# A change to a kernel

A Trainium2 kernel in Tile. Each change is traced through the code before it is run; then its result is given, and at the end why.

## The inputs

From the reference program:

~~~python
D_MODEL = 1024
BATCH = 1
SEQ = 512
DEPTH = 1
GLA_HEADS = 4
GLA_DK = 128
GLA_DV = 128
GLA_RANK = 16
GLA_TAU = 16.0
GLA_CHUNK = 64
CONV_CH = D_MODEL // 2
CONV_K = 3
SWA_Q_HEADS = 8
SWA_KV_HEADS = 2
SWA_HEAD_DIM = 64
SWA_WINDOW = 128
D_FF = 2816
FFN_CONV_K = 3
N_BRANCH = 3
EPS = 1e-6
MIX_SIZES = (
    GLA_HEADS * GLA_DK,
    GLA_HEADS * GLA_DK,
    GLA_HEADS * GLA_DV,
    GLA_HEADS * GLA_DV,
    GLA_RANK,
    CONV_CH,
    CONV_CH,
    CONV_CH,
    SWA_Q_HEADS * SWA_HEAD_DIM,
    SWA_KV_HEADS * SWA_HEAD_DIM,
    SWA_KV_HEADS * SWA_HEAD_DIM,
    N_BRANCH * D_MODEL,
)
D_IN_TOTAL = sum(MIX_SIZES)
kernel_name = 'hybrid_gla_shortconv_swa_sink_block'
_drawn_inputs = setup_inputs
def setup_inputs(seed: int = 0) -> dict:
    key = jax.random.key(seed)
    ks = jax.random.split(key, 17)
    f32 = jnp.float32
    def nrm(k, shape, scale):
        return jax.random.normal(k, shape, f32) * scale
    return {
        'x': nrm(ks[0], (BATCH, SEQ, D_MODEL), 1.0),
        'g_mix': 1.0 + nrm(ks[1], (DEPTH, D_MODEL), 0.02),
        'w_in': nrm(ks[2], (DEPTH, D_MODEL, D_IN_TOTAL), D_MODEL ** -0.5),
        'gla_w_alpha': nrm(ks[3], (DEPTH, GLA_RANK, GLA_HEADS * GLA_DK), GLA_RANK ** -0.5),
        'gla_b_alpha': nrm(ks[4], (DEPTH, GLA_HEADS * GLA_DK), 0.02),
        'gla_norm_g': 1.0 + nrm(ks[5], (DEPTH, GLA_HEADS * GLA_DV), 0.02),
        'conv_w': nrm(ks[6], (DEPTH, CONV_K, CONV_CH), CONV_K ** -0.5),
        'swa_sinks': nrm(ks[7], (DEPTH, SWA_Q_HEADS), 0.5),
        'w_gla_o': nrm(ks[8], (DEPTH, GLA_HEADS * GLA_DV, D_MODEL), (GLA_HEADS * GLA_DV) ** -0.5),
        'w_conv_o': nrm(ks[9], (DEPTH, CONV_CH, D_MODEL), CONV_CH ** -0.5),
        'w_swa_o': nrm(ks[10], (DEPTH, SWA_Q_HEADS * SWA_HEAD_DIM, D_MODEL), (SWA_Q_HEADS * SWA_HEAD_DIM) ** -0.5),
        'w_o': nrm(ks[11], (DEPTH, D_MODEL, D_MODEL), D_MODEL ** -0.5),
        'g_ffn': 1.0 + nrm(ks[12], (DEPTH, D_MODEL), 0.02),
        'w_up': nrm(ks[13], (DEPTH, D_MODEL, 2 * D_FF), D_MODEL ** -0.5),
        'ffn_conv_w': nrm(ks[14], (DEPTH, FFN_CONV_K, 2 * D_FF), FFN_CONV_K ** -0.5),
        'w_down': nrm(ks[15], (DEPTH, D_FF, D_MODEL), D_FF ** -0.5),
        'g_final': 1.0 + nrm(ks[16], (D_MODEL,), 0.02),
    }
def setup_inputs(seed=0):
    import zlib
    import numpy as np
    out = dict(_drawn_inputs(seed))
    spreads = {}
    factors = {'gla_b_alpha': 8.0,
     'gla_norm_g': 8.0,
     'swa_sinks': 34.157,
     'g_ffn': 4.452,
     'g_final': 8.157}
    for name, (base, spread) in spreads.items():
        noise = np.random.default_rng([zlib.crc32(name.encode()), seed]).standard_normal(out[name].shape)
        drawn = base * np.exp(spread * noise) if base else spread * noise
        out[name] = __import__('jax').numpy.asarray(drawn.astype(out[name].dtype))
    for name, factor in factors.items():
        out[name] = (out[name] * factor).astype(out[name].dtype)
    return out
~~~

## The kernel

This version passes the check below.

~~~python
from contextlib import ExitStack
import concourse.bass as bass
import concourse.tile as tile
from concourse import mybir
from concourse._compat import with_exitstack
F32 = mybir.dt.float32
F32R = mybir.dt.float32r
U32 = mybir.dt.uint32
AF = mybir.ActivationFunctionType
ALU = mybir.AluOpType
AX = mybir.AxisListType
P = 128
S = 512
D = 1024
NT = S // P
KT = D // P
GH = 4
SH = 8
DFF = 2816
NFF = DFF // P
EPS = 1e-6
NSLOT = 45
GAP = 5
NCONST = 7 * P
GQ, GK, GV, GR, GA = 0, 512, 1024, 1536, 2048
CX, CB, CC = 2064, 2576, 3088
SQ, SK, GT = 3600, 4112, 4368
@with_exitstack
def trunk(ctx, tc, x, g_mix, w_in, w_alpha, b_alpha, norm_g, conv_w, sinks, w_gla, w_conv, w_swa,
          w_o, g_ffn, w_up, fconv_w, w_down, g_final, consts, out):
    nc = tc.nc
    mm = nc.tensor.matmul
    pc = ctx.enter_context(tc.tile_pool(name="pc", bufs=1))
    pw = ctx.enter_context(tc.tile_pool(name="pw", bufs=2))
    ph = ctx.enter_context(tc.tile_pool(name="ph", bufs=1))
    ps = ctx.enter_context(tc.tile_pool(name="ps", bufs=8, space=bass.MemoryType.PSUM))
    small = ctx.enter_context(tc.tile_pool(name="small", bufs=4))
    def bank():
        return ps.tile([P, 512], F32, tag="b", name="bank")
    class W:
        def __init__(self):
            self.todo, self.raw, self.done, self.pieces = [], [], [], []
            self.after, self.hold = (), False
        def add(self, *loads, n=2048):
            self.todo.append((loads, n))
        def load(self):
            loads, n = self.todo[len(self.raw)]
            raw = pw.tile([P, 2048], F32, tag="raw", name="raw", bufs=3)
            for dst, src in loads:
                nc.sync.dma_start(out=dst(raw), in_=src)
            self.raw.append(raw)
        def prepare(self):
            i = len(self.done)
            n = self.todo[i][1]
            hi = pw.tile([P, 2048], F32R, tag="whi", name="whi")
            lo = pw.tile([P, 2048], F32R, tag="wlo", name="wlo")
            self.done.append((hi, lo))
            for c in range(0, n, 1024):
                self.pieces.append((i, slice(c, min(n, c + 1024))))
        def behind(self):
            stack = ExitStack()
            for ins in self.after:
                stack.enter_context(tc.issue_after(ins.ins))
            return stack
        def piece(self):
            if self.pieces and not self.hold:
                i, c = self.pieces.pop(0)
                (hi, lo), raw = self.done[i], self.raw[i]
                with self.behind():
                    nc.scalar.copy(out=hi[:, c], in_=raw[:, c])
                    nc.vector.tensor_sub(out=lo[:, c], in0=raw[:, c], in1=hi[:, c].bitcast(F32))
        def take(self, i):
            while len(self.raw) < min(i + 3, len(self.todo)):
                self.load()
            while len(self.done) < min(i + 2, len(self.todo)):
                self.prepare()
            while self.pieces and self.pieces[0][0] <= i:
                self.piece()
            return self.done[i]
    w = W()
    at = {}
    side = []
    def tick():
        w.piece()
        for task in list(side):
            if next(task, side) is side:
                side.remove(task)
    def drain():
        while side:
            tick()
    def block(name, *loads, n=2048):
        at[name] = len(w.todo)
        w.add(*loads, n=n)
    def cols(src, c0, c, k0=0, kt=KT):
        k = src[k0 * P:(k0 + kt) * P, c0:c0 + c].rearrange("(k p) c -> p k c", p=P)
        return (lambda raw: raw[:, :kt * c].rearrange("p (k c) -> p k c", c=c)), k
    for i in range(2):
        for nm, c0 in (("gq", GQ), ("gk", GK)):
            block(f"{nm}{i}", *(
                ((lambda raw, j=j: raw[:, 1024 * j:1024 * j + 1024].rearrange("p (k c) -> p k c", c=P)),
                 w_in[:, c0 + j * P:c0 + j * P + P].rearrange("(k p) c -> p k c", p=P)) for j in range(2)
            ) if nm + str(i) == "gq0" else (cols(w_in, c0 + 256 * i, 256),))
    for i in range(2):
        block(f"gv{i}", cols(w_in, GV, 512, 4 * i, 4))
    for i in range(2):
        loads = []
        for two in range(2):
            c0 = SQ + two * 256 + i * 128
            for t in range(2):
                loads.append((
                    lambda raw, two=two, t=t: raw.rearrange("p (k t w x) -> p k t w x", k=KT, t=2, w=2)[:, :, t, two, :],
                    w_in[:, c0 + t * 64:c0 + t * 64 + 64].rearrange("(k p) x -> p k x", p=P),
                ))
        block(f"sq{i}", *loads)
    block("skv", cols(w_in, SK, 256))
    for i in range(2):
        for nm, c0 in (("cx", CX), ("cc", CC), ("cb", CB)):
            block(f"{nm}{i}", cols(w_in, c0 + 256 * i, 256))
    for i in range(2):
        block(f"gr{i}", cols(w_in, GR, 512, 4 * i, 4))
    for j in range(4):
        for b in range(3):
            block(f"gt{j}{b}", cols(w_in, GT + b * D + 256 * j, 256))
        block(
            f"ya{j}",
            (lambda raw: raw[:, :1024].rearrange("p (k c) -> p k c", c=256),
             w_gla[:, 256 * j:256 * j + 256].rearrange("(k p) c -> p k c", p=P)),
            (lambda raw: raw[:, 1024:].rearrange("p (k c) -> p k c", c=256),
             w_conv[:, 256 * j:256 * j + 256].rearrange("(k p) c -> p k c", p=P)),
        )
        block(
            f"yb{j}",
            (lambda raw: raw[0:64, :1024].rearrange("p (k c) -> p k c", c=256),
             w_swa[0:256, 256 * j:256 * j + 256].rearrange("(k p) c -> p k c", p=64)),
            (lambda raw: raw[64:128, :1024].rearrange("p (k c) -> p k c", c=256),
             w_swa[256:512, 256 * j:256 * j + 256].rearrange("(k p) c -> p k c", p=64)),
            n=1024,
        )
    for c in range(2):
        for i in range(2):
            block(f"wo{c}{i}", cols(w_o, 512 * c, 512, 4 * i, 4))
    for i in range(NFF // 2):
        block(f"ug{i}", cols(w_up, 256 * i, 256))
        block(f"uu{i}", cols(w_up, DFF + 256 * i, 256))
    DOWN = [(0, 2)] + [(2 + 4 * i, 4) for i in range(5)]
    for c in range(2):
        for i, (k0, kt) in enumerate(DOWN):
            block(f"wd{c}{i}", cols(w_down, 512 * c, 512, k0, kt), n=512 * kt)
    def by_channel(acc, hi, lo, xh, xl, kt=KT, n=slice(0, S)):
        todo = []
        for k in range(kt):
            todo += [(hi(k), xh(k)), (hi(k), xl(k))]
        todo += [(lo(k), xh(k)) for k in range(kt)]
        for i, (a, b) in enumerate(todo):
            mm(acc[:, n], a, b[:, n], start=i == 0, stop=i == len(todo) - 1)
            if i % 12 == 11:
                tick()
    def by_token(acc, xh, xl, hi, lo, kt, start, stop):
        for k in range(kt):
            mm(acc, xh(k), hi(k), start=start and k == 0, stop=False)
            mm(acc, xl(k), hi(k), start=False, stop=False)
        for k in range(kt):
            mm(acc, xh(k), lo(k), start=False, stop=stop and k == kt - 1)
        tick()
    def split(hi, lo, src):
        nc.scalar.copy(out=hi, in_=src)
        nc.vector.tensor_sub(out=lo, in0=src, in1=hi.bitcast(F32))
    def rstd_of(ss, n, tag, log=False):
        shape = list(ss.shape)
        v = small.tile(shape, F32, tag=tag + "v", name="v")
        r = small.tile(shape, F32, tag=tag + "r", name="r")
        t = small.tile(shape, F32, tag=tag + "t", name="t")
        nc.vector.tensor_scalar(out=v, in0=ss, scalar1=1.0 / n, scalar2=EPS, op0=ALU.mult, op1=ALU.add)
        if log:
            nc.scalar.activation(out=t, in_=v, func=AF.Ln)
            nc.scalar.activation(out=r, in_=t, func=AF.Exp, scale=-0.5)
        else:
            nc.scalar.activation(out=t, in_=v, func=AF.Sqrt)
            nc.vector.reciprocal(out=r, in_=t)
        u = small.tile(shape, F32, tag=tag + "u", name="u")
        nc.vector.tensor_mul(out=u, in0=r, in1=r)
        nc.vector.tensor_mul(out=u, in0=u, in1=v)
        nc.vector.tensor_scalar(out=u, in0=u, scalar1=-0.5, scalar2=1.5, op0=ALU.mult, op1=ALU.add)
        nc.vector.tensor_mul(out=r, in0=r, in1=u)
        return r
    def rstd_1(ss, e, n, tag, log=False):
        v = small.tile([P, 1], F32, tag=tag + "v", name="v")
        r = small.tile([P, 1], F32, tag=tag + "r", name="r")
        t = small.tile([P, 1], F32, tag=tag + "t", name="t")
        if log:
            nc.scalar.activation(out=t, in_=ss, func=AF.Ln, scale=1.0 / n, bias=e[0])
            rstd_1.last = nc.scalar.activation(out=r, in_=t, func=AF.Exp, scale=-0.5)
        else:
            nc.scalar.activation(out=t, in_=ss, func=AF.Sqrt, scale=1.0 / n, bias=e[0])
            nc.vector.reciprocal(out=r, in_=t)
        nc.vector.tensor_scalar(out=v, in0=ss, scalar1=-0.5 / n, scalar2=e[1], op0=ALU.mult, op1=ALU.add)
        nc.vector.tensor_scalar(out=v, in0=v, scalar1=r, scalar2=r, op0=ALU.mult, op1=ALU.mult)
        nc.vector.tensor_scalar(out=r, in0=v, scalar1=1.5, scalar2=r, op0=ALU.add, op1=ALU.mult)
        return r
    def rstd_part(ss, n, tag):
        e = small.tile([P, 2], F32, tag=tag + "e", name="e")
        nc.vector.tensor_scalar(out=e[:, 0:1], in0=ss, scalar1=1.0 / n, scalar2=EPS, op0=ALU.mult, op1=ALU.add)
        nc.vector.tensor_scalar_mul(e[:, 1:2], e[:, 0:1], -0.5)
        return e[:, 0:1], e[:, 1:2]
    zero = pc.tile([P, 256], F32, name="zero")
    nc.vector.memset(zero, 0.0)
    idle = bank()
    def warm(n):
        for _ in range(n):
            mm(idle[:, 0:256], zero[:, 0:P], zero, start=True, stop=True)
    warm(6)
    cm_S = ExitStack()
    pS = cm_S.enter_context(tc.tile_pool(name="pS", bufs=NSLOT, side="right"))
    cm_U = ExitStack()
    pU = cm_U.enter_context(tc.tile_pool(name="pU", bufs=1))
    def slot(dt=F32, name="s"):
        return pS.tile([P, 512], dt, tag="s", name=name)
    epsc = pc.tile([P, 2], F32, name="epsc")
    nc.vector.memset(epsc[:, 0:1], EPS)
    nc.vector.memset(epsc[:, 1:2], -0.5 * EPS)
    nc.scalar.preload_act_table_set("natural_log_exp_and_others")
    cst = pc.tile([P, NCONST], F32, name="cst")
    nc.sync.dma_start(out=cst[:, 0:128], in_=consts[:, 0:128])
    ident, tri, mask, dist, after, after_t, upto_t = (cst[:, i * P:(i + 1) * P] for i in range(7))
    hs = [ph.tile([P, D], F32, name=f"h{t}") for t in range(NT)]
    rows = pc.tile([64, 3, P], F32, name="rows")
    grow = pc.tile([8, P], F32, name="grow")
    def load_x(t):
        nc.sync.dma_start(out=hs[t], in_=x[t * P:(t + 1) * P, :])
    load_x(0)
    nc.sync.dma_start(out=grow, in_=g_mix.rearrange("(j p) -> j p", p=P))
    load_x(1)
    first, w.todo[0] = w.todo[0], (w.todo[0][0][:1], 2048)
    w.load()
    w.prepare()
    for t in (2, 3):
        load_x(t)
    for dst, src in first[0][1:]:
        nc.sync.dma_start(out=dst(w.raw[0]), in_=src)
    w.load()
    gaw_raw = slot(name="gaw_raw")[:, 0:128].rearrange("p (k c) -> p k c", c=16)
    nc.sync.dma_start(out=gaw_raw, in_=w_in[:, GA:GA + 16].rearrange("(k p) c -> p k c", p=P))
    wa_raw = slot(name="wa_raw")[0:96]
    for i in range(6):
        nc.sync.dma_start(out=wa_raw[16 * i:16 * i + 16], in_=w_alpha)
    ba = slot(name="ba")
    nc.sync.dma_start(out=ba, in_=b_alpha[None, :].to_broadcast([P, 512]))
    nc.sync.dma_start(out=cst[:, P:NCONST], in_=consts[:, P:NCONST])
    w.load()
    nc.sync.dma_start(out=rows[0:44], in_=fconv_w.rearrange("t (j p) -> j t p", p=P))
    nc.sync.dma_start(out=rows[44:48], in_=conv_w.rearrange("t (j p) -> j t p", p=P))
    ng = slot(name="ng")
    nc.sync.dma_start(out=ng, in_=norm_g[None, :].to_broadcast([P, 512]))
    sk = pc.tile([P, SH], F32, name="sk")
    nc.sync.dma_start(out=sk, in_=sinks[None, :].to_broadcast([P, SH]))
    uh = pU.tile([P, KT, S], F32R, name="uh")
    ul = pU.tile([P, KT, S], F32R, name="ul")
    def x_norm(t):
        a = [slot(name="xn") for _ in range(2)]
        sq = pS.tile([P, D], mybir.dt.bfloat16, tag="s", name="sq")
        ss = small.tile([P, 1], F32, tag="xss", name="ss")
        nc.scalar.activation(out=sq, in_=hs[t], func=AF.Square, accum_out=ss)
        r = rstd_1(ss, (epsc[:, 0:1], epsc[:, 1:2]), D, "x", log=True)
        for i in range(2):
            x_norm.last = nc.vector.tensor_scalar_mul(a[i], hs[t][:, 512 * i:512 * i + 512], r)
        return a
    def x_transpose(t, a, tps):
        for k in range(KT):
            c = 256 * (k // 4) + P * (t % 2)
            nc.tensor.transpose(tps[k % 4][:, c:c + P], a[k // 4][:, k % 4 * P:k % 4 * P + P], ident)
    def x_split(two, tps):
        c = slice(256 * two, 256 * two + 256)
        for k in range(KT):
            tp = tps[k % 4][:, k // 4 * 256:k // 4 * 256 + 256]
            hi = nc.scalar.activation(out=uh[:, k, c], in_=tp, func=AF.Copy, scale=gmix[:, k:k + 1])
            lo = nc.vector.scalar_tensor_tensor(out=ul[:, k, c], in0=tp, scalar=gmix[:, k:k + 1],
                                                in1=uh[:, k, c].bitcast(F32), op0=ALU.mult, op1=ALU.subtract)
        return hi, lo
    def uhk(k):
        return uh[:, k, :]
    def ulk(k):
        return ul[:, k, :]
    def a_tile(name, j, n=slice(0, S), acc=None, by_j=False):
        if by_j:
            hi, lo = (a.rearrange("p (j k c) -> p j k c", j=2, c=P)[:, j] for a in w.take(at[name]))
        else:
            hi, lo = (a.rearrange("p (k j c) -> p j k c", j=2, c=P)[:, j] for a in w.take(at[name]))
        acc = acc or bank()
        by_channel(acc, lambda k: hi[:, k, :], lambda k: lo[:, k, :], uhk, ulk, n=n)
        return acc
    def b_tiles(name):
        accs = [bank() for _ in range(NT)]
        for i in range(2):
            hi, lo = (a.rearrange("p (k c) -> p k c", c=512) for a in w.take(at[f"{name}{i}"]))
            for t in range(NT):
                tok = slice(t * P, (t + 1) * P)
                by_token(accs[t], lambda k: uh[:, 4 * i + k, tok], lambda k: ul[:, 4 * i + k, tok],
                         lambda k: hi[:, k, :], lambda k: lo[:, k, :], 4, i == 0, i == 1)
                if i:
                    yield t, accs[t]
    qs, ks = [None] * GH, [None] * GH
    def got_q(h, acc):
        qs[h] = slot(name="q")
        nc.scalar.activation(out=qs[h], in_=acc, func=AF.Copy, scale=float(P) ** -0.5)
    def got_k(h, acc):
        ks[h] = slot(name="k")
        nc.vector.tensor_copy(out=ks[h], in_=acc)
    gaws = [slot(F32R, name="gaw").rearrange("p (k c) -> p k c", c=P) for _ in range(2)]
    for gaw in gaws:
        nc.gpsimd.memset(gaw.bitcast(F32), 0.0)
    halves = [slice(0, 256), slice(256, 512)]
    pieces, w.pieces = w.pieces, []
    a0, a1 = x_norm(0), x_norm(1)
    tps = [bank() for _ in range(4)]
    x_transpose(0, a0, tps)
    cwp = bank()
    nc.tensor.transpose(cwp[:, 0:8], grow, ident[0:8, 0:8])
    gmix = pc.tile([P, 8], F32, name="gmix")
    nc.vector.tensor_copy(out=gmix, in_=cwp[:, 0:8])
    x_transpose(1, a1, tps)
    w.after = x_norm.last, rstd_1.last
    w.pieces = pieces[:1]
    w.piece()
    a2 = x_norm(2)
    w.after = x_split(0, tps)
    a3 = x_norm(3)
    acc0, acc1 = bank(), bank()
    tps = [bank() for _ in range(4)]
    w.hold = True
    a_tile("gq0", 0, halves[0], acc0, True)
    w.hold = False
    x_transpose(2, a2, tps)
    w.pieces = pieces[1:] + w.pieces
    w.piece()
    x_transpose(3, a3, tps)
    w.after = x_split(1, tps)
    a_tile("gq0", 1, halves[0], acc1, True)
    a_tile("gq0", 0, halves[1], acc0, True)
    got_q(0, acc0)
    a_tile("gq0", 1, halves[1], acc1, True)
    got_q(1, acc1)
    la = []
    def log_a():
        wa = slot(F32R, name="wa")[0:96]
        with w.behind():
            for j, gaw in enumerate(gaws):
                raw = gaw_raw[:, 4 * j:4 * j + 4]
                for i in range(3):
                    nc.scalar.copy(out=gaw[:, :, 32 * i:32 * i + 16], in_=raw)
                for i in range(3):
                    nc.vector.tensor_sub(out=gaw[:, :, 32 * i + 16:32 * i + 32], in0=raw,
                                         in1=gaw[:, :, 32 * i:32 * i + 16].bitcast(F32))
            nc.scalar.copy(out=wa, in_=wa_raw)
            nc.vector.tensor_sub(out=wa[64:96], in0=wa_raw[64:96], in1=wa[64:96].bitcast(F32))
        w.after = ()
        yield
        gap = bank()
        for k in range(KT):
            mm(gap, gaws[k // 4][:, k % 4, :], uh[:, k, :], start=k == 0, stop=False)
            mm(gap, gaws[k // 4][:, k % 4, :], ul[:, k, :], start=False, stop=k == KT - 1)
        gl = slot(F32R, name="gl")[0:96]
        nc.scalar.copy(out=gl, in_=gap[0:96])
        nc.vector.tensor_sub(out=gl[32:64], in0=gap[32:64], in1=gl[32:64].bitcast(F32))
        yield
        yield
        zs = []
        for t in range(NT):
            g = bank()
            mm(g, gl[:, t * P:(t + 1) * P], wa, start=True, stop=True)
            z = slot(name="z")
            nc.vector.tensor_add(out=z, in0=g, in1=ba)
            zs.append(z)
        yield
        es = []
        for z in zs:
            e = slot(name="e")
            nc.scalar.activation(out=e, in_=z, func=AF.Abs)
            nc.scalar.activation(out=e, in_=e, func=AF.Exp, scale=-1.0)
            nc.scalar.activation(out=e, in_=e, func=AF.Ln, bias=1.0)
            es.append(e)
            if len(es) == 2:
                yield
        yield
        for z, e in zip(zs, es):
            nc.vector.scalar_tensor_tensor(out=z, in0=z, scalar=0.0, in1=e, op0=ALU.min, op1=ALU.subtract)
            la.append(z)
    ATs, qIs, kTs, decs = [None] * GH, [None] * GH, [None] * GH, [None] * GH
    def factors(h):
        hc = slice(h * P, (h + 1) * P)
        ATs[h] = slot(name="AT")
        nc.gpsimd.memset(ATs[h], 0.0)
        while len(la) < NT:
            yield
        bps = bank()
        for t in range(NT):
            mm(bps[:, t * P:(t + 1) * P], la[t][:, hc], tri, start=True, stop=True)
        B = slot(name="B")
        nc.scalar.copy(out=B, in_=bps)
        yield
        B8 = B.rearrange("p (c i) -> p c i", i=64)
        B4 = B.rearrange("p (n i) -> p n i", i=128)
        d1, d2, d3 = slot(name="d1"), slot(name="d2"), slot(name="d3")
        v8 = d1.rearrange("p (c i) -> p c i", i=64)
        d24 = d2.rearrange("p (n i) -> p n i", i=128)
        d34 = d3.rearrange("p (n i) -> p n i", i=128)
        nc.gpsimd.tensor_sub(out=d24, in0=B4, in1=B4[:, :, 127:128].to_broadcast([P, 4, 128]))
        nc.vector.tensor_sub(out=v8, in0=B8, in1=B8[:, :, 31:32].to_broadcast([P, 8, 64]))
        nc.vector.tensor_sub(out=d34, in0=B4, in1=B4[:, :, 63:64].to_broadcast([P, 4, 128]))
        yield
        E2 = slot(name="E2")
        nc.scalar.activation(out=E2, in_=d1, func=AF.Exp, scale=-1.0)
        nc.scalar.activation(out=d1, in_=d1, func=AF.Exp)
        nc.scalar.activation(out=d34[:, :, 64:128], in_=d34[:, :, 64:128], func=AF.Exp)
        nc.scalar.activation(out=d34[:, :, 0:64], in_=d34[:, :, 0:64], func=AF.Exp, scale=-1.0)
        yield
        nc.scalar.activation(out=d2, in_=d2, func=AF.Exp, scale=-1.0)
        nc.scalar.activation(out=B, in_=B, func=AF.Exp)
        while qs[h] is None or ks[h] is None:
            yield
        q4 = qs[h].rearrange("p (n i) -> p n i", i=128)
        k4 = ks[h].rearrange("p (n i) -> p n i", i=128)
        nc.vector.tensor_mul(out=d1, in0=d1, in1=qs[h])
        nc.vector.tensor_mul(out=E2, in0=E2, in1=ks[h])
        nc.vector.tensor_mul(out=d34[:, :, 64:128], in0=d34[:, :, 64:128], in1=q4[:, :, 64:128])
        nc.vector.tensor_mul(out=d34[:, :, 0:64], in0=d34[:, :, 0:64], in1=k4[:, :, 0:64])
        yield
        decs[h] = small.tile([P, 4], F32, tag="dec", name="dec")
        nc.vector.tensor_copy(out=decs[h], in_=B4[:, :, 127])
        nc.gpsimd.tensor_mul(out=d2, in0=d2, in1=ks[h])
        nc.gpsimd.tensor_mul(out=B, in0=B, in1=qs[h])
        qIs[h] = B
        yield
        aps, xps = bank(), bank()
        for n in range(NT):
            c = slice(n * P, (n + 1) * P)
            mm(aps[:, c], E2[:, c], d1[:, c], start=True, stop=True)
        for n in range(NT):
            c = slice(n * P, (n + 1) * P)
            mm(xps[64 * (n % 2):64 * (n % 2) + 64, n // 2 * P:n // 2 * P + P], d3[:, n * P:n * P + 64], d3[:, c],
               start=True, stop=True)
        yield
        AT4 = ATs[h].rearrange("p (n i) -> p n i", i=128)
        nc.vector.copy_predicated(AT4, mask.bitcast(U32)[:, None, :].to_broadcast([P, 4, P]),
                                  aps.rearrange("p (n i) -> p n i", i=128))
        for i in range(2):
            nc.scalar.copy(out=ATs[h][0:64].rearrange("p (m n i) -> p n m i", m=2, n=2)[:, i, :, 64:128],
                           in_=xps[64 * i:64 * i + 64, 0:256].rearrange("p (m i) -> p m i", m=2)[:, :, 64:128])
        kps = bank()
        for n in range(NT - 1):
            c = slice(n * P, (n + 1) * P)
            nc.tensor.transpose(kps[:, c], d2[:, c], ident)
        yield
        kTs[h] = slot(name="kT")
        nc.scalar.copy(out=kTs[h][:, 0:384], in_=kps[:, 0:384])
    side.append(log_a())
    tick()
    for j in range(2):
        side.append(factors(j))
    for j in range(2):
        got_k(j, a_tile("gk0", j))
    for j in range(2):
        side.append(factors(2 + j))
    for j in range(2):
        got_q(2 + j, a_tile("gq1", j))
    for j in range(2):
        got_k(2 + j, a_tile("gk1", j))
    cwp = bank()
    for t in range(3):
        nc.tensor.transpose(cwp[:, 64 * t:64 * t + 48], rows[0:48, t, :], ident[0:48, 0:48])
    cw = pc.tile([P, 3, 48], F32, name="cw")
    nc.vector.tensor_copy(out=cw, in_=cwp[:, 0:192].rearrange("p (t j) -> p t j", t=3)[:, :, 0:48])
    vs = []
    for t, acc in b_tiles("gv"):
        v = slot(name="v")
        nc.scalar.copy(out=v, in_=acc)
        vs.append(v)
    Os = [None] * NT
    def normed(n, O):
        sq = slot(name="osq")
        nc.scalar.activation(out=sq, in_=O, func=AF.Square)
        yield
        ss = small.tile([P, GH], F32, tag="oss", name="oss")
        nc.vector.reduce_sum(ss, sq.rearrange("p (h v) -> p h v", h=GH), axis=AX.X)
        r = rstd_of(ss, P, "o", log=True)
        yield
        O4 = O.rearrange("p (h v) -> p h v", h=GH)
        nc.vector.tensor_mul(out=O4, in0=O4, in1=r[:, :, None].to_broadcast([P, GH, P]))
        nc.gpsimd.tensor_mul(out=O, in0=O, in1=ng)
        Os[n] = O
    def states():
        while None in kTs:
            yield
        St = None
        for n in range(NT):
            c = slice(n * P, (n + 1) * P)
            ops = bank()
            for h in range(GH):
                hc = slice(h * P, (h + 1) * P)
                mm(ops[:, hc], ATs[h][:, c], vs[n][:, hc], start=True, stop=n == 0)
                if n:
                    mm(ops[:, hc], qIs[h][:, c], St[:, hc], start=False, stop=True)
            if n < NT - 1:
                sps = bank()
                for h in range(GH):
                    hc = slice(h * P, (h + 1) * P)
                    mm(sps[:, hc], kTs[h][:, c], vs[n][:, hc], start=True, stop=True)
            yield
            if n < NT - 1:
                Sn = slot(name="St")
                if n == 0:
                    nc.vector.tensor_copy(out=Sn, in_=sps)
                else:
                    for h in range(GH):
                        hc = slice(h * P, (h + 1) * P)
                        nc.vector.scalar_tensor_tensor(out=Sn[:, hc], in0=St[:, hc], scalar=decs[h][:, n:n + 1],
                                                       in1=sps[:, hc], op0=ALU.mult, op1=ALU.add)
                St = Sn
            O = slot(name="O")
            nc.scalar.copy(out=O, in_=ops)
            side.append(normed(n, O))
            yield
    side.append(states())
    lower, upper = slice(0, 64), slice(64, 128)
    sqs = [None] * SH
    for t in range(4):
        acc = a_tile(f"sq{t // 2}", t % 2)
        for g, (a, b) in enumerate(((lower, upper), (upper, lower))):
            q = slot(F32R, name="sq")
            nc.scalar.activation(out=q[a], in_=acc[a], func=AF.Copy, scale=0.125)
            nc.vector.scalar_tensor_tensor(out=q[b], in0=acc[a], scalar=0.125, in1=q[a].bitcast(F32),
                                           op0=ALU.mult, op1=ALU.subtract)
            sqs[4 * g + t] = q
    acc = a_tile("skv", 0)
    skh, skl = [slot(F32R, name="skh") for _ in range(2)], slot(F32R, name="skl")
    for g, (a, b) in enumerate(((lower, upper), (upper, lower))):
        for c in (a, b):
            nc.scalar.copy(out=skh[g][c], in_=acc[a])
        nc.vector.tensor_sub(out=skl[a], in0=acc[a], in1=skh[g][a].bitcast(F32))
    acc = a_tile("skv", 1)
    svT = slot(name="svT")
    nc.vector.tensor_copy(out=svT, in_=acc)
    bias = [slot(name="bias") for _ in range(2)]
    for h in range(SH):
        nc.gpsimd.tensor_scalar_mul(bias[h // 4][:, h % 4 * P:h % 4 * P + P], dist, 2.0 ** -(h + 1))
    osh = [slot(F32R, name="osh") for _ in range(4)]
    osl = [slot(F32R, name="osl") for _ in range(4)]
    sv = slot(name="sv")
    def values():
        vps = bank()
        for t in range(NT):
            c = slice(t * P, (t + 1) * P)
            nc.tensor.transpose(vps[:, c], svT[:, c], ident)
        yield
        nc.vector.tensor_copy(out=sv, in_=vps)
    none = pc.tile([P, P], F32, name="none")
    nc.gpsimd.memset(none, -1e30)
    def window(n):
        c = slice(n * P, (n + 1) * P)
        kc = slice(n * P - P, n * P + P) if n else slice(0, 256)
        cur = slice(P, 2 * P) if n else slice(0, P)
        mx = small.tile([P, SH], F32, tag="mx", name="mx")
        sb = [None] * SH
        def scores(pr):
            sps = [bank() for _ in range(2)]
            for i in range(2):
                for g in range(2):
                    rg = slice(64 * g, 64 * g + 64)
                    q = sqs[4 * g + 2 * pr + i]
                    s_ = sps[g][:, 256 * i:256 * i + 256]
                    mm(s_, q[:, c], skh[g][:, kc], start=True, stop=False)
                    mm(s_, q[rg, c], skl[rg, kc], start=False, stop=True)
            return sps
        def biased(pr, sps):
            for g in range(2):
                s = slot(name="sc")[:, 0:256].rearrange("p (i j) -> p i j", i=2)
                ps2 = sps[g].rearrange("p (i j) -> p i j", i=2)
                nc.scalar.copy(out=s, in_=ps2[:, :, cur])
                nc.vector.copy_predicated(s, after.bitcast(U32)[:, None, :].to_broadcast([P, 2, P]),
                                          ps2[:, :, 0:P] if n else none[:, None, :].to_broadcast([P, 2, P]))
                for i in range(2):
                    h = 4 * g + 2 * pr + i
                    nc.vector.tensor_tensor_reduce(out=s[:, i, :], in0=s[:, i, :],
                                                   in1=bias[g][:, h % 4 * P:h % 4 * P + P], scale=1.0, scalar=-3e38,
                                                   op0=ALU.add, op1=ALU.max, accum_out=mx[:, h:h + 1])
                    sb[h] = s[:, i, :]
        s0 = scores(0)
        yield
        s1 = scores(1)
        biased(0, s0)
        yield
        biased(1, s1)
        nm = small.tile([P, SH], F32, tag="nm", name="nm")
        nc.vector.tensor_max(out=mx, in0=mx, in1=sk)
        nc.vector.tensor_scalar_mul(nm, mx, -1.0)
        es = small.tile([P, SH], F32, tag="es", name="es")
        nc.vector.tensor_add(out=es, in0=sk, in1=nm)
        yield
        nc.scalar.activation(out=es, in_=es, func=AF.Exp)
        rs = small.tile([P, SH], F32, tag="rs", name="rs")
        for h in range(SH):
            nc.scalar.activation(out=sb[h], in_=sb[h], func=AF.Exp, bias=nm[:, h:h + 1], accum_out=rs[:, h:h + 1])
        yield
        yield
        nc.vector.tensor_add(out=rs, in0=rs, in1=es)
        nc.vector.reciprocal(out=rs, in_=rs)
        for h in range(SH):
            nc.vector.tensor_scalar_mul(sb[h], sb[h], rs[:, h:h + 1])
        yield
        kts = range(0 if n else 1, 2)
        pts, pps = {}, []
        for g in range(2):
            pps.append(bank())
            for i in range(4):
                nc.tensor.transpose(pps[g][:, i * P:(i + 1) * P], sb[4 * g + i], ident)
        yield
        for kt in kts:
            for g in range(2):
                pts[kt, g] = slot(name="pt")
                nc.vector.tensor_mul(out=pts[kt, g].rearrange("p (i q) -> p i q", i=4),
                                     in0=pps[g].rearrange("p (i q) -> p i q", i=4),
                                     in1=(upto_t if kt else after_t)[:, None, :].to_broadcast([P, 4, P]))
        yield
        ops = bank()
        for kt in kts:
            for g in range(2):
                t = n - 1 + kt
                mm(ops[64 * g:64 * g + 64, :], sv[:, t * P + 64 * g:t * P + 64 * g + 64], pts[kt, g],
                   start=kt == kts[0], stop=kt == 1)
        yield
        for i in range(4):
            split(osh[i][:, c], osl[i][:, c], ops[:, i * P:(i + 1) * P])
    def windows():
        for n in range(NT):
            side.append(window(n))
            for _ in range(GAP):
                yield
    side.append(values())
    side.append(windows())
    def conv3(acc, cwj, name):
        y = slot2(name=name)
        nc.scalar.activation(out=y, in_=acc, func=AF.Copy, scale=cw[:, 2, cwj:cwj + 1])
        nc.vector.scalar_tensor_tensor(out=y[:, 1:], in0=acc[:, :S - 1], scalar=cw[:, 1, cwj:cwj + 1],
                                       in1=y[:, 1:], op0=ALU.mult, op1=ALU.add)
        nc.vector.scalar_tensor_tensor(out=y[:, 2:], in0=acc[:, :S - 2], scalar=cw[:, 0, cwj:cwj + 1],
                                       in1=y[:, 2:], op0=ALU.mult, op1=ALU.add)
        return y
    slot2 = slot
    och, ocl = [], []
    for i in range(2):
        xs_ = []
        for j in range(2):
            acc = a_tile(f"cx{i}", j)
            a = slot(name="cx")
            nc.scalar.copy(out=a, in_=acc)
            xs_.append(a)
        ys = []
        for j in range(2):
            acc = a_tile(f"cc{i}", j)
            nc.vector.tensor_mul(out=xs_[j], in0=acc, in1=xs_[j])
            ys.append(conv3(xs_[j], 44 + 2 * i + j, "cy"))
        for j in range(2):
            acc = a_tile(f"cb{i}", j)
            nc.vector.tensor_mul(out=ys[j], in0=acc, in1=ys[j])
            hi, lo = slot(F32R, name="och"), slot(F32R, name="ocl")
            split(hi, lo, ys[j])
            och.append(hi)
            ocl.append(lo)
    ogh = [slot(F32R, name="ogh") for _ in range(4)]
    ogl = [slot(F32R, name="ogl") for _ in range(4)]
    def gated(t, acc):
        c = slice(t * P, (t + 1) * P)
        s = slot(name="sg")
        nc.scalar.activation(out=s, in_=acc, func=AF.Sigmoid)
        nc.vector.tensor_mul(out=s, in0=acc, in1=s)
        nc.vector.tensor_mul(out=s, in0=s, in1=Os[t])
        yield
        yield
        tp = bank()
        for h in range(GH):
            nc.tensor.transpose(tp[:, h * P:(h + 1) * P], s[:, h * P:(h + 1) * P], ident)
        yield
        for h in range(GH):
            split(ogh[h][:, c], ogl[h][:, c], tp[:, h * P:(h + 1) * P])
    for t, acc in b_tiles("gr"):
        side.append(gated(t, acc))
    mh, ml = [], []
    for j in range(4):
        gts = []
        for b in range(3):
            for i in range(2):
                acc = a_tile(f"gt{j}{b}", i)
                g = slot(name="g")
                nc.scalar.activation(out=g, in_=acc, func=AF.Sigmoid)
                gts.append(g)
        assert not side
        ya = [a.rearrange("p (b k c) -> p b k c", b=2, c=256) for a in w.take(at[f"ya{j}"])]
        for b, (xh, xl) in enumerate(((ogh, ogl), (och, ocl), (osh, osl))):
            if b == 2:
                yb = [a[:, :1024].rearrange("p (k c) -> p k c", c=256) for a in w.take(at[f"yb{j}"])]
            hi, lo = (ya[0][:, b], ya[1][:, b]) if b < 2 else yb
            for i in range(2):
                c = slice(i * P, (i + 1) * P)
                acc = bank()
                by_channel(acc, lambda k: hi[:, k, c], lambda k: lo[:, k, c], lambda k: xh[k], lambda k: xl[k], 4)
                g = gts[2 * b + i]
                nc.vector.tensor_mul(out=g, in0=acc, in1=g)
                m = gts[i]
                if b == 1:
                    nc.gpsimd.tensor_add(out=m, in0=m, in1=g)
                if b == 2:
                    nc.vector.tensor_add(out=m, in0=m, in1=g)
                    hi_, lo_ = slot(F32R, name="mh"), slot(F32R, name="ml")
                    split(hi_, lo_, m)
                    mh.append(hi_)
                    ml.append(lo_)
    cm_U.close()
    pU = cm_U.enter_context(tc.tile_pool(name="pU2", bufs=1))
    uh = pU.tile([P, KT, S], F32R, name="uh2")
    ul = pU.tile([P, KT, S], F32R, name="ul2")
    gf = [slot(name="gf") for _ in range(2)]
    for i in range(2):
        nc.gpsimd.dma_start(out=gf[i], in_=g_ffn[None, 512 * i:512 * i + 512].to_broadcast([P, 512]))
    he = []
    hss = [small.tile([P, 2], F32, tag="hss", name="hss") for _ in range(NT)]
    def add_to_h(t, c, acc, ss, sq):
        cc = slice(512 * c, 512 * c + 512)
        nc.vector.tensor_add(out=hs[t][:, cc], in0=acc, in1=hs[t][:, cc])
        nc.scalar.activation(out=sq, in_=hs[t][:, cc], func=AF.Square, accum_out=ss[:, c:c + 1])
    def h_norm(t):
        r = rstd_1(hss[t][:, 1:2], he[t], D, "h")
        a = [slot(name="hn") for _ in range(2)]
        for i in range(2):
            nc.vector.scalar_tensor_tensor(out=a[i], in0=hs[t][:, 512 * i:512 * i + 512], scalar=r,
                                           in1=gf[i], op0=ALU.mult, op1=ALU.mult)
        return a
    def h_split(t, a):
        for i in range(2):
            tp = bank()
            for k in range(4):
                nc.tensor.transpose(tp[:, k * P:(k + 1) * P], a[i][:, k * P:(k + 1) * P], ident)
            tp4 = tp.rearrange("p (k t) -> p k t", k=4)
            c = slice(t * P, (t + 1) * P)
            split(uh[:, 4 * i:4 * i + 4, c], ul[:, 4 * i:4 * i + 4, c], tp4)
    def wo_part(accs, c, i, t):
        hi, lo = (a.rearrange("p (k c) -> p k c", c=512) for a in w.take(at[f"wo{c}{i}"]))
        tok = slice(t * P, (t + 1) * P)
        by_token(accs[t], lambda k: mh[4 * i + k][:, tok], lambda k: ml[4 * i + k][:, tok],
                 lambda k: hi[:, k, :], lambda k: lo[:, k, :], 4, i == 0, i == 1)
    accs = [bank() for _ in range(NT)]
    for i in range(2):
        for t in range(NT):
            wo_part(accs, 0, i, t)
            if i:
                add_to_h(t, 0, accs[t], hss[t], slot(name="hsq"))
                he.append(rstd_part(hss[t][:, 0:1], D, "h"))
    accs = [bank() for _ in range(NT)]
    hn = []
    for two in range(2):
        for i in range(2):
            for t in (2 * two, 2 * two + 1):
                wo_part(accs, 1, i, t)
                if i:
                    add_to_h(t, 1, accs[t], hss[t], slot(name="hsq"))
                    hn.append(h_norm(t))
                elif two:
                    h_split(t - 2, hn[t - 2])
    first3 = [("ug0", 0), ("ug0", 1), ("uu0", 0)]
    early = []
    for i, (name, j) in enumerate(first3):
        early.append(a_tile(name, j, halves[0]))
        if i:
            h_split(1 + i, hn[1 + i])
    cm_S.close()
    cm_F = ExitStack()
    pF = cm_F.enter_context(tc.tile_pool(name="pF", bufs=1, side="right"))
    def slot2(name="s"):
        return pF.tile([P, 512], F32, tag="t", name=name, bufs=22)
    gf = pF.tile([P, D], F32, name="gf")
    nc.gpsimd.dma_start(out=gf, in_=g_final[None, :].to_broadcast([P, D]))
    def up_tile(name, j):
        if early and (name, j) in first3:
            return a_tile(name, j, halves[1], early.pop(0))
        return a_tile(name, j)
    prods = []
    xs = [None] * len(DOWN)
    def split_prods(i):
        k0, kt = DOWN[i]
        xs[i] = [[], []]
        for k in range(kt):
            for part, name in zip(xs[i], ("xh", "xl")):
                part.append(pF.tile([P, 512], F32R, tag="t", name=name, bufs=22))
            split(xs[i][0][k], xs[i][1][k], prods[k0 + k])
            yield
    for i in range(NFF // 2):
        gs = []
        if i == NFF // 2 - 1:
            side.append(split_prods(0))
        for j in range(2):
            y = conv3(up_tile(f"ug{i}", j), 2 * i + j, "yg")
            nc.scalar.activation(out=y, in_=y, func=AF.Silu)
            gs.append(y)
        for j in range(2):
            y = conv3(up_tile(f"uu{i}", j), NFF + 2 * i + j, "yu")
            p = pF.tile([P, 512], F32, name=f"p{2 * i + j}")
            nc.vector.tensor_mul(out=p, in0=y, in1=gs[j])
            prods.append(p)
    ss2 = [small.tile([P, 2], F32, tag="fss", name="fss") for _ in range(NT)]
    def down_part(accs, c, i, t):
        kt = DOWN[i][1]
        hi, lo = (a[:, :512 * kt].rearrange("p (k c) -> p k c", c=512) for a in w.take(at[f"wd{c}{i}"]))
        tok = slice(t * P, (t + 1) * P)
        by_token(accs[t], lambda k: xs[i][0][k][:, tok], lambda k: xs[i][1][k][:, tok],
                 lambda k: hi[:, k, :], lambda k: lo[:, k, :], kt, i == 0, i == len(DOWN) - 1)
    last = len(DOWN) - 1
    fe = []
    for c in range(2):
        accs = [bank() for _ in range(NT)]
        for i in range(last + 1 if c == 0 else last - 1):
            drain()
            side.append(split_prods((i + 1) % len(DOWN)))
            for t in range(NT):
                down_part(accs, c, i, t)
                if i == last:
                    add_to_h(t, 0, accs[t], ss2[t], slot2(name="fsq"))
                    fe.append(rstd_part(ss2[t][:, 0:1], D, "f"))
                    nc.gpsimd.tensor_mul(out=hs[t][:, 0:512], in0=hs[t][:, 0:512], in1=gf[:, 0:512])
    drain()
    side.append(split_prods(last))
    for two in range(2):
        for i in (last - 1, last):
            for t in (2 * two, 2 * two + 1):
                down_part(accs, 1, i, t)
                if i == last:
                    add_to_h(t, 1, accs[t], ss2[t], slot2(name="fsq"))
                    r = rstd_1(ss2[t][:, 1:2], fe[t], D, "f")
                    nc.scalar.activation(out=hs[t][:, 0:512], in_=hs[t][:, 0:512], func=AF.Copy, scale=r)
                    nc.vector.scalar_tensor_tensor(out=hs[t][:, 512:], in0=hs[t][:, 512:], scalar=r,
                                                   in1=gf[:, 512:], op0=ALU.mult, op1=ALU.mult)
                    nc.sync.dma_start(out=out[t * P:(t + 1) * P, :], in_=hs[t])
            drain()
    cm_F.close()
    cm_U.close()
_INS = ["x", "g_mix", "w_in", "gla_w_alpha", "gla_b_alpha", "gla_norm_g", "conv_w", "swa_sinks", "w_gla_o",
        "w_conv_o", "w_swa_o", "w_o", "g_ffn", "w_up", "ffn_conv_w", "w_down", "g_final"]
def _constants():
    import numpy as np
    i = np.arange(P)
    ident = np.eye(P, dtype=np.float32)
    tri = np.where(i[:, None] <= i[None, :], np.float32(1 / 16), np.float32(0))
    same = (i[:, None] // 64) == (i[None, :] // 64)
    mask = ((i[:, None] <= i[None, :]) & same).astype(np.float32)
    dist = -((i[:, None] - i[None, :]) % P).astype(np.float32)
    after = (i[None, :] > i[:, None]).astype(np.float32)
    return np.concatenate([ident, tri, mask, dist, after, after.T, 1 - after.T], axis=1).astype(np.float32)
def kernel(**inputs):
    import numpy as np
    import concourse.bacc as bacc
    from concourse.bass_utils import run_bass_kernel_spmd
    nc = bacc.Bacc("TRN2", target_bir_lowering=False, num_devices=1)
    arrays, args = {}, []
    for name in _INS + ["consts"]:
        if name == "consts":
            a = _constants()
        else:
            a = np.ascontiguousarray(inputs[name])
            if name != "g_final":
                a = a[0]
        arrays[f"in_{name}"] = a
        args.append(nc.dram_tensor(f"in_{name}", a.shape, mybir.dt.from_np(a.dtype), kind="ExternalInput").ap())
    out = nc.dram_tensor("out", (S, D), F32, kind="ExternalOutput").ap()
    with tile.TileContext(nc, schedule_with_timeline_sim=True) as tc:
        trunk(tc, *args, out)
    r = run_bass_kernel_spmd(nc, [arrays], core_ids=[0])
    return r.results[0]["out"].reshape(1, S, D)
~~~

## The check

Each version is built for the chip and then run in the instruction-level simulator with its race detector on. The run must end, and the outputs must be finite and agree with the reference within bounds. A version can fail by a data race, a semaphore race, a deadlock, NaN or inf, wrong values, a read of memory that it has not written, or a refusal by the build. The simulator fills memory that was never written with NaN and refuses most reads of bytes that still belong to an earlier tile. Tile gives a tile its slot at its first write; tiles of one tag take their slots in the order in which the code first writes them, while other ready work may be reordered; a deadlock over slots is found when the kernel is built.

## Change 1, to the kernel above

~~~diff
--- before.py
+++ after.py
@@ -103,15 +103,7 @@
     for i in range(2):
         block(f"gv{i}", cols(w_in, GV, 512, 4 * i, 4))
     for i in range(2):
-        loads = []
-        for two in range(2):
-            c0 = SQ + two * 256 + i * 128
-            for t in range(2):
-                loads.append((
-                    lambda raw, two=two, t=t: raw.rearrange("p (k t w x) -> p k t w x", k=KT, t=2, w=2)[:, :, t, two, :],
-                    w_in[:, c0 + t * 64:c0 + t * 64 + 64].rearrange("(k p) x -> p k x", p=P),
-                ))
-        block(f"sq{i}", *loads)
+        block(f"sq{i}", cols(w_in, SQ + 256 * i, 256))
     block("skv", cols(w_in, SK, 256))
     for i in range(2):
         for nm, c0 in (("cx", CX), ("cc", CC), ("cb", CB)):
@@ -280,13 +272,13 @@
         return uh[:, k, :]
     def ulk(k):
         return ul[:, k, :]
-    def a_tile(name, j, n=slice(0, S), acc=None, by_j=False):
-        if by_j:
+    def a_tile(name, j, n=slice(0, S), acc=None):
+        if name == "gq0":
             hi, lo = (a.rearrange("p (j k c) -> p j k c", j=2, c=P)[:, j] for a in w.take(at[name]))
         else:
             hi, lo = (a.rearrange("p (k j c) -> p j k c", j=2, c=P)[:, j] for a in w.take(at[name]))
         acc = acc or bank()
-        by_channel(acc, lambda k: hi[:, k, :], lambda k: lo[:, k, :], uhk, ulk, n=n)
+        by_channel(acc, lambda k: hi[:, k], lambda k: lo[:, k], uhk, ulk, n=n)
         return acc
     def b_tiles(name):
         accs = [bank() for _ in range(NT)]
@@ -327,17 +319,17 @@
     acc0, acc1 = bank(), bank()
     tps = [bank() for _ in range(4)]
     w.hold = True
-    a_tile("gq0", 0, halves[0], acc0, True)
+    a_tile("gq0", 0, halves[0], acc0)
     w.hold = False
     x_transpose(2, a2, tps)
     w.pieces = pieces[1:] + w.pieces
     w.piece()
     x_transpose(3, a3, tps)
     w.after = x_split(1, tps)
-    a_tile("gq0", 1, halves[0], acc1, True)
-    a_tile("gq0", 0, halves[1], acc0, True)
+    a_tile("gq0", 1, halves[0], acc1)
+    a_tile("gq0", 0, halves[1], acc0)
     got_q(0, acc0)
-    a_tile("gq0", 1, halves[1], acc1, True)
+    a_tile("gq0", 1, halves[1], acc1)
     got_q(1, acc1)
     la = []
     def log_a():
@@ -521,21 +513,22 @@
             yield
     side.append(states())
     lower, upper = slice(0, 64), slice(64, 128)
-    sqs = [None] * SH
+    sqs = []
     for t in range(4):
         acc = a_tile(f"sq{t // 2}", t % 2)
-        for g, (a, b) in enumerate(((lower, upper), (upper, lower))):
+        for a, b in ((lower, upper), (upper, lower)):
             q = slot(F32R, name="sq")
             nc.scalar.activation(out=q[a], in_=acc[a], func=AF.Copy, scale=0.125)
             nc.vector.scalar_tensor_tensor(out=q[b], in0=acc[a], scalar=0.125, in1=q[a].bitcast(F32),
                                            op0=ALU.mult, op1=ALU.subtract)
-            sqs[4 * g + t] = q
+            sqs.append(q)
     acc = a_tile("skv", 0)
-    skh, skl = [slot(F32R, name="skh") for _ in range(2)], slot(F32R, name="skl")
-    for g, (a, b) in enumerate(((lower, upper), (upper, lower))):
-        for c in (a, b):
-            nc.scalar.copy(out=skh[g][c], in_=acc[a])
-        nc.vector.tensor_sub(out=skl[a], in0=acc[a], in1=skh[g][a].bitcast(F32))
+    skh, skl = ([slot(F32R, name=name) for _ in range(2)] for name in ("skh", "skl"))
+    for g, a in enumerate((lower, upper)):
+        for b in (lower, upper):
+            nc.scalar.copy(out=skh[g][b], in_=acc[a])
+        for b in (lower, upper):
+            nc.vector.tensor_sub(out=skl[g][b], in0=acc[a], in1=skh[g][a].bitcast(F32))
     acc = a_tile("skv", 1)
     svT = slot(name="svT")
     nc.vector.tensor_copy(out=svT, in_=acc)
@@ -564,11 +557,11 @@
             sps = [bank() for _ in range(2)]
             for i in range(2):
                 for g in range(2):
-                    rg = slice(64 * g, 64 * g + 64)
+                    rg = upper if i else lower
                     q = sqs[4 * g + 2 * pr + i]
                     s_ = sps[g][:, 256 * i:256 * i + 256]
                     mm(s_, q[:, c], skh[g][:, kc], start=True, stop=False)
-                    mm(s_, q[rg, c], skl[rg, kc], start=False, stop=True)
+                    mm(s_, q[rg, c], skl[g][rg, kc], start=False, stop=True)
             return sps
         def biased(pr, sps):
             for g in range(2):
~~~

### Trace

1. The hunks in order.
- Hunk 1: blocks `sq0`, `sq1` become one plain load each, `cols(w_in, SQ + 256 * i, 256)`. This touches the column order in tag `raw` of `pw`, with one DMA per block instead of four.
- Hunk 2: `a_tile` picks its layout by `name == "gq0"`; `hi[:, k, :]` becomes `hi[:, k]`.
- Hunk 3: the four `gq0` calls drop the argument `True`.
- Hunk 4: `sqs` is filled by `append`. `skl` becomes two tiles of tag `s` in `pS` (one more of NSLOT = 45), each written on both partition halves: two more VectorE `tensor_sub`.
- Hunk 5: `rg` follows `i` instead of `g`; the second matmul reads `skl[g][rg, kc]` into PSUM tile `sps[g]`.

2. Hunks 2 and 3. Only the four `gq0` calls passed `True`, so the name test selects the same calls. `hi` has shape [128, 8, 128], and `hi[:, k]` is the same [128, 128] view as `hi[:, k, :]`.

3. Hunk 1: which head lands where? `cols` writes `raw[:, :2048]` as (k = 8, c = 256), the whole tile, so `piece()` reads no unwritten byte. `a_tile` views it as `(k j c)` with j = 2, c = 128, so tile t holds columns SQ + 256·(t//2) + 128·(t%2) = SQ + 128t. Partitions 0–63 are head 2t and partitions 64–127 are head 2t+1. The last tile, t = 3, ends at 3600 + 512 = 4112 = SK, in bounds.

4. The `sqs` order. For t = 0 the appends give index 0 (a = lower, head 0) and index 1 (a = upper, head 1); t = 1 gives 2 and 3; t = 3 gives 6 and 7. So `sqs[h]` is head h. The high part sits in half `a`: lower for even h, upper for odd h. The low part sits in the other half.

5. `scores`: h = 4g + 2pr + i has the parity of i. For i = 0 the high part is in `lower` and `rg = lower`; for i = 1 both are `upper`. The first matmul contracts [qh; ql] or [ql; qh] with `skh[g]`, which holds kh on both halves, giving (qh + ql)·kh. The second gives qh·kl. Heads 0–3 use g = 0 and heads 4–7 use g = 1, as before, and `biased` uses the same h for `bias` and `mx`. The arithmetic is unchanged.

6. Who writes `skl[g][rg, kc]`? `tensor_sub(out=skl[g][b], in0=acc[a], in1=skh[g][a].bitcast(F32))` runs for both b, over 64 partitions × 512 columns each. Both halves of both tiles are written, after the two ScalarE copies to `skh[g]`. Each instruction has one PSUM input and one SBUF input, both starting at half `a`, so the VectorE rule on two SBUF inputs in different quadrants is not met. The shift from `a` to `b` is between dim-0 slices starting at 0 or 64. `q[rg]` and `skl[g][rg]` start on the same partition, as the row tile requires. ScalarE and VectorE both read `acc`; Tile serialises same-bank pairs of two engines.

7. PSUM flags in `sps[g]`. For i = 0, `start=True` writes columns 0–255 and the second matmul adds. For i = 1, `start=True` clears the bank's bits after the first group has ended, writes columns 256–511, and the next matmul adds. The data of columns 0–255 stays, so both sums survive.

8. Do two different row tiles now write one bank? The TensorE stream of one `scores(pr)` call, with bank and rows:
- M1 sps0, rows 0–127; M2 sps0, rows 0–63 (i = 0, g = 0)
- M3 sps1, rows 0–127; M4 sps1, rows 0–63 (i = 0, g = 1)
- M5 sps0, rows 0–127; M6 sps0, rows 64–127 (i = 1, g = 0)
- M7 sps1, rows 0–127; M8 sps1, rows 64–127 (i = 1, g = 1)

Before the change `rg` followed g, so `sps[0]` saw only the row tile at 0 and `sps[1]` only the row tile at 64. Now M2 (row tile 0) and M6 (row tile 64) both write `sps[0]`, on all 128 partitions; M4 and M8 do the same in `sps[1]`. The Trainium skill, page "PSUM — Partial Sum Buffer", states that different row tiles must not access one bank at the same time, that software has to synchronise them, and that disjoint columns of a bank still collide. Tile gives two TensorE instructions queue order only, which is not enough across row tiles. No semaphore separates M2 from M6: M5 is a write to other columns from the same engine.

9. Does the spacing close it? Between M2 and M6 stand M3, M4 and M5, two of them full-array. The Trainium skill, page "TensorE: Matmul & The Clock Gate", states that matmuls start and end in program order. That orders starts among starts and ends among ends; it does not say that M2 has ended before M6 starts. M5 uses rows 0–63 as M2 does, and three 256-column streams lie between, so a real overlap of M2 and M6 is unlikely. Whether an intervening full-array matmul counts as synchronisation between row tiles, the Trainium skill does not say. No printed line orders the pair. It occurs in all eight calls, from n = 0, pr = 0 to n = 3, pr = 1.

10. Does the extra `skl` slot exceed 45 slots of tag `s`? Long-lived tiles while windows run: `sqs` 8, `skh` 2, `skl` 2, `bias` 2, `sv` 1, `Os` 4, `osh`/`osl` 8, which makes 27.
- At the first ticks `ATs`, `qIs`, `kTs`, `vs` (16) are mostly finished: `states` has 8 yields and the six tiles `sq0`…`skv` give 12 ticks.
- A window holds 4 `sc` tiles, then up to 4 `pt` tiles. With GAP = 5 and ten yields per window, two overlap, for about 8.
- The convolution adds `cx` 2, `cy` 2 and `och`/`ocl` up to 8. During i = 1 that is 27 + 8 + 4 + 4 = 43, and `osh`/`osl` take slots only at their first write.
- `ogh`/`ogl` and `sg` arrive later, as `sqs`, `skh`, `skl` are freed after the last `scores` call.

The peak is near 45 but not shown to pass it. A short excess is a wait on `sc` or `pt` tiles whose readers need no further slot beyond a few `pt`. A slot deadlock at build remains a smaller possibility.

11. Weighing. Head order, high/low placement, written bytes and accumulation flags all close in steps 3 to 7. The slot count is tight without a demonstrated cycle; if a cycle existed it would be met first, at build. The open item is step 8: two row tiles writing the same bank with nothing but queue order between them, which the old layout avoided by tying `rg` to the bank index g. The spacing in step 9 leaves a real chance of a pass. The forecast is a PSUM bank conflict at the first `scores(0)` of window 0, between M2 and M6 in `sps[0]`.

Verdict before the run: it fails with a data race (chance of passing: 42 in 100).

### Result

The version failed with a data race.

~~~text
PsumBankConflict: PSUM bank conflict (core 0): PE WRITE(bank_1374) and the earlier PE WRITE(bank_1374) both use PSUM bank 7, partitions 0-31, and nothing orders them: the earlier instruction is PE instruction #672 and engine PE is only synchronized with PE instructions through #642. PSUM collision: two Tensor Engine matmuls from different row tiles (stationary operands at SBUF partitions 0 and 64, tiling mode 64x128) write the same PSUM bank quadrant (partitions 0-127 and 0-127) without ordering. The PE array runs different row tiles of one tiling mode concurrently; on trn2 this is NRT error 1004 (PSUM_COLLISION) at 4 or more fp32 columns per matmul and silently wrong sums at 1-2 columns.
Prior Instruction I-1377 :  PE Matmult out=[dt.float32@bank_1374_set:[[512, 128], [1, 256]]] in=[dt.float32r@skl_1274_set:[[512, 64], [1, 256]], dt.float32r@sq_1013_set:[[512, 64], [1, 128]]] start_tensor_calc=False stop_tensor_calc=True tile_size=(64, 128) tile_position=(0, 0) 
Current Instruction I-1381 :  PE Matmult out=[dt.float32@bank_1374_set+256:[[512, 128], [1, 256]]] in=[dt.float32r@skl_1274_set+32768:[[512, 64], [1, 256]], dt.float32r@sq_1016_set+32768:[[512, 64], [1, 128]]] start_tensor_calc=False stop_tensor_calc=True tile_size=(64, 128) tile_position=(64, 0)  update:S[PE_49]+=6
~~~

## Trying a fix

Step 8 found it: I-1377 is M2 (rows 0–63) and I-1381 is M6 (rows 64–127, column offset 256), both in bank_1374. The line `rg = upper if i else lower` set it off. A repair must keep both row tiles out of one bank; contracting all 128 rows does.

~~~diff
--- before.py
+++ after.py
@@ -558,9 +558,8 @@
             for i in range(2):
                 for g in range(2):
-                    rg = upper if i else lower
                     q = sqs[4 * g + 2 * pr + i]
                     s_ = sps[g][:, 256 * i:256 * i + 256]
                     mm(s_, q[:, c], skh[g][:, kc], start=True, stop=False)
-                    mm(s_, q[rg, c], skl[g][rg, kc], start=False, stop=True)
+                    mm(s_, q[:, c], skl[g][:, kc], start=False, stop=True)
             return sps
         def biased(pr, sps):
~~~

Every matmul of `scores` now uses the full array, so no two row tiles meet in a bank and queue order suffices. Both halves of `skl[g]` are written, so no NaN enters. The sum gains ql·kl, a tiny term of the exact product. No slot is added, and the failing version had already been built and run. The remaining risk is a later fault that this one hid, such as wrong values. Chance of passing: 93 in 100.

The patched version passed the check.

The pass confirms that contracting all 128 rows removes the conflict and keeps the outputs within bounds; it was not run on a chip. The patch cures the fault: no row tile is left in `scores`, so queue order suffices. It gives up the 64-row second matmul and the choice of half by `i`, and adds ql·kl, whose effect on accuracy no run measured separately. The plain `sq` loads and both `skl` tiles stay. Keeping both row tiles out of one bank is not the only repair, as the try had it: making M6 wait for the completion of M2, and likewise M8 for M4, would also meet the rule.

## Why change 1 failed

The rule comes from the Trainium skill, page "PSUM — Partial Sum Buffer": matmuls from different row tiles of one tiling mode must not write one bank × quadrant unsynchronised, and software must order them. In the passing kernel `rg = slice(64 * g, 64 * g + 64)` followed the bank index of `sps[g]`, so each bank saw one 64-row tile. On a chip an overlap means error 1004 at 256 columns.

The trace in hindsight. Step 8 decided it: it named M2 and M6 in `sps[0]`, the kind of pair that the message reports. Step 10 is false in "ten yields per window": `window` has nine. Step 9's "a real overlap of M2 and M6 is unlikely" was a guess. The result settles that the checker does not accept the intervening full-array matmuls as ordering; it settles nothing about timing on the chip. The slot doubt of step 10, which rested on an estimated peak, is closed: the failing version built, and the patched version keeps both `skl` tiles without a deadlock.

To carry over. When a change alters which partitions a matmul's operands of 64 rows or fewer start at, or which bank such a matmul writes, list for each PSUM bank × quadrant the row tiles of one tiling mode that write it, and check that only one of them does, that the matmuls contract all 128 rows, or that a wait for completion or an explicit drain orders the different row tiles; disjoint columns and TensorE queue order do not separate two row tiles of one tiling mode.
